# A change to a kernel

A Trainium2 kernel in Tile. Each change is traced through the code before it is run; then its result is given, and at the end why.

## The inputs

From the reference program:

~~~python
D_MODEL = 2048
BATCH = 1
SEQ = 256
DEPTH = 2
MIX_WIDTH = D_MODEL
GLA_HEADS = 8
GLA_DV = (MIX_WIDTH // 2) // GLA_HEADS
GLA_DK = GLA_DV // 2
GLA_GATE_RANK = 16
GLA_GATE_TAU = 16.0
GLA_CHUNK = 64
SB_HEADS = 8
SB_DH = (MIX_WIDTH // 2) // SB_HEADS
SB_BLOCK = 128
D_FF = 4 * D_MODEL
EPS = 1e-6
COL_SIZES = (
    GLA_HEADS * GLA_DK,
    GLA_HEADS * GLA_DK,
    GLA_HEADS * GLA_DV,
    GLA_HEADS * GLA_DV,
    GLA_GATE_RANK,
    SB_HEADS * SB_DH,
    SB_HEADS * SB_DH,
    SB_HEADS * SB_DH,
)
D_IN = sum(COL_SIZES)
COL_SPLITS = tuple(int(v) for v in np.cumsum(COL_SIZES)[:-1])
kernel_name = "hybrid_gla_stickbreaking_parallel_heads"
_drawn_inputs = setup_inputs
def setup_inputs(seed: int = 0) -> dict:
    key = jax.random.key(seed)
    ks = jax.random.split(key, 16)
    f32 = jnp.float32
    nrm = lambda k, shape, s: jax.random.normal(k, shape, f32) * s
    gain = lambda k, shape: 1.0 + 0.02 * jax.random.normal(k, shape, f32)
    return {
        "x": jax.random.normal(ks[0], (BATCH, SEQ, D_MODEL), f32),
        "attn_norm": gain(ks[1], (DEPTH, D_MODEL)),
        "w_in": nrm(ks[2], (DEPTH, D_MODEL, D_IN), D_MODEL ** -0.5),
        "w_gate_up": nrm(ks[3], (DEPTH, GLA_GATE_RANK, GLA_HEADS * GLA_DK), GLA_GATE_RANK ** -0.5),
        "b_gate": nrm(ks[4], (DEPTH, GLA_HEADS * GLA_DK), 0.1),
        "gla_out_norm": gain(ks[5], (DEPTH, GLA_DV)),
        "sb_q_norm": gain(ks[6], (DEPTH, SB_DH)),
        "sb_k_norm": gain(ks[7], (DEPTH, SB_DH)),
        "sb_out_norm": gain(ks[8], (DEPTH, SB_DH)),
        "w_o": nrm(ks[9], (DEPTH, MIX_WIDTH, D_MODEL), MIX_WIDTH ** -0.5),
        "mlp_norm": gain(ks[10], (DEPTH, D_MODEL)),
        "w_up": nrm(ks[11], (DEPTH, D_MODEL, D_FF), D_MODEL ** -0.5),
        "w_down": nrm(ks[12], (DEPTH, D_FF, D_MODEL), D_FF ** -0.5),
    }
def setup_inputs(seed=0):
    import zlib
    import numpy as np
    out = dict(_drawn_inputs(seed))
    spreads = {}
    factors = {'b_gate': 2.973,
     'gla_out_norm': 6.064,
     'sb_q_norm': 7.746,
     'sb_k_norm': 8.0,
     'sb_out_norm': 3.82}
    for name, (base, spread) in spreads.items():
        noise = np.random.default_rng([zlib.crc32(name.encode()), seed]).standard_normal(out[name].shape)
        drawn = base * np.exp(spread * noise) if base else spread * noise
        out[name] = __import__('jax').numpy.asarray(drawn.astype(out[name].dtype))
    for name, factor in factors.items():
        out[name] = (out[name] * factor).astype(out[name].dtype)
    return out
~~~

## The kernel

This version passes the check below. Parts that the changes do not touch are left out, as marked.

~~~python
import heapq
import math
from contextlib import ExitStack, nullcontext
import concourse.bass as bass
import concourse.tile as tile
from concourse import mybir
from concourse._compat import with_exitstack
from concourse.masks import make_identity
F32 = mybir.dt.float32
F32R = mybir.dt.float32r
BF16 = mybir.dt.bfloat16
AF = mybir.ActivationFunctionType
ALU = mybir.AluOpType
AX = mybir.AxisListType
P = 128
EPS = 1e-6
WARM0, WARM1 = 8, 13
T2 = 5
FAST = (1, 3, 5, 6)
EACH = [0, 0, 1, 1, 1, 1, 2, 3, 3, 3, 3, 2, 5, 5, 5, 5, 4, 6, 6, 6, 6, 4, 7, 7], FAST, (2, 4)
FEWER = [0, 0, 1, 1, 1, 1, 2, 3, 3, 3, 3, 2, 5, 5, 4, 6, 6, 6, 6, 4, 7, 7], (1, 3, 6), (2, 4)
FAST_OF = {"sxh": (0, 1, 3, 5, 6), "sx": FAST}
TWO_WAYS = (("sxh", 0),)
O0 = [4, 4, 5, 6, 6, 5, 7, 0, 0, 0, 0, 7, 1, 1, 1, 1, 2, 2, 2, 2, 3, 3], (0, 1, 2), (5, 7)
O1 = [4, 4, 5, 0, 0, 0, 0, 5, 6, 1, 1, 1, 1, 6, 2, 2, 2, 2, 7, 7, 3, 3], (0, 1, 2), (5, 6)
SEEDED = (("down", 0), ("down", 1), ("o", 1))
MORE = [0, 0, 0, 0, 2, 1, 1, 1, 1, 2, 3, 3, 3, 3, 4, 5, 5, 5, 5, 4, 6, 6, 6, 6, 7, 7], (0, 1, 3, 5, 6), (2, 4)
OWN = {("up", 0): MORE, ("up", 0, 0): EACH}
CAST, AHEAD_BY = 3, 1
RING, LOWS, ADDS, RAWS = 5, 4, 2, 3
BIG = ("up", "down", "iv", "ik", "iq")
DEPTH = 2
D = 2048
T = 256
NT = T // P
KT = D // P
DFF = 4 * D
H = 8
DK = 64
DV = 128
CHUNK = 64
RANK = 16
GATE_TAU = 16.0
NEG = -1e30
C_GQ, C_GK, C_GV, C_GG = 0, 512, 1024, 2048
C_LR = 3072
C_SQ, C_SK, C_SV = 3088, 4112, 5136
AHEAD = {"iv": C_SV, "ik": C_SK, "iq": C_GQ}
class Plan:
    GAP = 0.06
    class Piece:
        def __init__(self, engine, length, fn, deps, lag, take, sure, give):
            self.engine, self.length, self.fn, self.lag = engine, length, fn, lag
            self.take, self.sure, self.give = take, sure, give
            self.deps = deps
            self.users = []
            self.after = []
    def __init__(self):
        self.pieces = []
    def add(self, engine, length, fn, *deps, lag=0.0, take=0, sure=0, give=0):
        flat = []
        for d in deps:
            flat.extend(d if isinstance(d, (list, tuple)) else [d])
        self.pieces.append(Plan.Piece(engine, length, fn, [d for d in flat if d], lag, take, sure, give))
        return self.pieces[-1]
    def run(self):
        for p in self.pieces:
            p.deps = p.deps + p.after
            for d in p.deps:
                d.users.append(p)
        t = 0.0
        for p in self.pieces:
            if p.engine == "PE":
                p.due = t
                t += p.length
        wait = {p: len(p.deps) for p in self.pieces}
        topo = [p for p in self.pieces if not p.deps]
        for p in topo:
            for u in p.users:
                wait[u] -= 1
                if not wait[u]:
                    topo.append(u)
        assert len(topo) == len(self.pieces)
        for p in reversed(topo):
            if p.engine != "PE":
                p.due = min([u.due for u in p.users], default=t) - p.length - p.lag - self.GAP
        line = {e: [p for p in self.pieces if p.engine == e] for e in ("PE", "SP", "POOL")}
        free = dict.fromkeys(("PE", "SP", "POOL", "DVE", "ACT"), 0.0)
        left = {p: len(p.deps) for p in self.pieces}
        at = dict.fromkeys(self.pieces, 0.0)
        ready = {"DVE": [], "ACT": []}
        order, events, count = [], [], 0
        left_tiles, sure = T2, 0
        for p in self.pieces:
            if not p.deps:
                events.append((0.0, count, p, 0))
                count += 1
        came = set()
        while events:
            now, _, p, give = heapq.heappop(events)
            left_tiles += give
            sure -= give
            if p is not None:
                if p.engine in ready:
                    heapq.heappush(ready[p.engine], (p.due, count, p))
                else:
                    came.add(p)
                count += 1
            for e in free:
                if free[e] > now + 1e-9:
                    continue
                if e in ready:
                    can = [
                        r for r in ready[e]
                        if not r[2].take or left_tiles > 1 or left_tiles and sure + r[2].sure
                    ]
                    if not can:
                        continue
                    p = min(can)[2]
                    ready[e].remove(min(can))
                    heapq.heapify(ready[e])
                    left_tiles -= p.take
                    sure += p.sure
                elif line[e] and line[e][0] in came:
                    p = line[e].pop(0)
                else:
                    continue
                order.append(p)
                free[e] = now + p.length
                heapq.heappush(events, (free[e], count, None, p.give))
                count += 1
                for u in p.users:
                    at[u] = max(
                        at[u], free[e] + p.lag + (0.0 if u.engine == e else self.GAP)
                    )
                    left[u] -= 1
                    if not left[u]:
                        heapq.heappush(events, (at[u], count, u, 0))
                        count += 1
        assert len(order) == len(self.pieces)
        for p in order:
            if p.fn:
                p.fn()
        return max(free.values())
@with_exitstack
def trunk_kernel(
    ctx: ExitStack,
    tc: tile.TileContext,
    x,
    attn_norm,
    w_in,
    w_gate_up,
    b_gate,
    gla_out_norm,
    sb_q_norm,
    sb_k_norm,
    sb_out_norm,
    w_o,
    mlp_norm,
    w_up,
    w_down,
    out,
):
    nc = tc.nc
    PSUM = bass.MemoryType.PSUM
    uid = [0]
    def nm(s):
        uid[0] += 1
        return f"{s}_{uid[0]}"
    cpool = ctx.enter_context(tc.tile_pool(name="const", bufs=1, side="right"))
    xpool = ctx.enter_context(tc.tile_pool(name="resid", bufs=1, side="right"))
    apool = ctx.enter_context(tc.tile_pool(name="acts", bufs=17))
    ppool = ctx.enter_context(tc.tile_pool(name="parts", bufs=4))
    wpool = ctx.enter_context(tc.tile_pool(name="weights", bufs=3, side="right"))
    tpool = ctx.enter_context(tc.tile_pool(name="temps", bufs=2, side="right"))
    spool = ctx.enter_context(tc.tile_pool(name="stats", bufs=6, side="right"))
    pools = {}
    scopes = {}
    def open_scope(space, **want):
        if space in scopes:
            scopes.pop(space).close()
        es = scopes[space] = ExitStack()
        for key, bufs in want.items():
            pools[key] = es.enter_context(
                tc.tile_pool(
                    name=nm(key), bufs=bufs, reuse_waits="tile",
                    **({"space": PSUM} if space == "psum" else {}),
                )
            )
    ctx.callback(lambda: [scopes.pop(k).close() for k in ("psum", "sbuf")])
    def act_tile(dt, shape=(P, 4, T)):
        return apool.tile(list(shape), dt, tag="act", name=nm("act"))
    def ps_tile():
        return pools["ps"].tile([P, 512], F32, tag="ps", name=nm("ps"))
    def acc_tile():
        return pools["acc"].tile([P, 2, 512], F32, tag="acc", name=nm("acc"))
    MLP = ("whi5", "dlo", "sxh", "sx", "ts", "raw2", "chi", "sxk", "sxhk")
    ATT = ("wg", "ident16", "mask16", "tri", "nones", "gmask", "reset", "v4", "lr", "lrT", "ha", "hh", "hl", "hA", "on", "dec", "S", "kdz", "row", "bc", "eg")
    MANUAL = {mybir.EngineType.PE, mybir.EngineType.DVE, mybir.EngineType.Activation}
    def tmp(tag, shape, dt=F32, bufs=2):
        pool = pools["att"] if tag in ATT else pools["mlp"] if tag in MLP else tpool
        return pool.tile(list(shape), dt, tag=tag, name=nm(tag), bufs=bufs)
    def att_psum():
        open_scope("psum", acc=2, ps=4)
    def new_bank(m):
        return pools["m"].tile([P, 512], F32, tag=f"m{m}", name=nm(f"m{m}_"))
    unused = {}
    def mlp_psum(first):
        order = (1, 6, 5, 7) if first else (5, 7, 1, 6)
        open_scope("psum", m=1)
        unused.update((m, new_bank(m)) for m in (*order, 2, 4, 3, 8))
    def bank(m):
        return unused.pop(m, None) or new_bank(m)
    att_psum()
    def stat(n):
        return spool.tile([P, n], F32, tag=f"st{n}", name=nm("st"))
    def f32(ap):
        return ap.bitcast(F32)
    nc.scalar.preload_act_table_set("natural_log_exp_and_others")
    ident = cpool.tile([P, P], F32, name="ident")
    make_identity(nc, ident)
    kdz = {}
    kc = {}
    def new_kdz():
        kdz["t"] = tmp("kdz", [P, 3, 512], bufs=1)
        nc.gpsimd.memset(kdz["t"], 0.0)
    def build_constants():
        for key, shape, dt in (
            ("ident16", (P, P), BF16), ("mask16", (P, P), BF16), ("tri", (P, P), F32R),
            ("nones", (P, P), F32R), ("gmask", (P, CHUNK), F32), ("reset", (P, T), F32),
        ):
            kc[key] = tmp(key, shape, dt, bufs=1)
        ident16, mask16, tri, nones, gmask, reset = (
            kc[k] for k in ("ident16", "mask16", "tri", "nones", "gmask", "reset")
        )
        nc.vector.tensor_copy(ident16, ident)
        nc.gpsimd.memset(mask16, 0.0)
        nc.gpsimd.affine_select(
            out=mask16, in_=mask16, compare_op=ALU.is_gt, fill=NEG,
            base=0, pattern=[[1, P]], channel_multiplier=-1,
        )
        tri_f, nones_f = (tmp("t2", [P, 512], bufs=T2)[:, :P] for _ in range(2))
        nc.gpsimd.memset(tri_f, -1.0)
        nc.gpsimd.affine_select(
            out=tri_f, in_=tri_f, compare_op=ALU.is_ge, fill=0.0,
            base=0, pattern=[[-1, P]], channel_multiplier=1,
        )
        nc.vector.tensor_copy(tri, tri_f)
        nc.gpsimd.memset(nones_f, -1.0)
        nc.vector.tensor_copy(nones, nones_f)
        nc.gpsimd.memset(gmask, 1.0)
        for half in range(2):
            nc.gpsimd.affine_select(
                out=gmask[half * CHUNK : (half + 1) * CHUNK, :],
                in_=gmask[half * CHUNK : (half + 1) * CHUNK, :],
                compare_op=ALU.is_ge, fill=0.0,
                base=0, pattern=[[1, CHUNK]], channel_multiplier=-1,
            )
        nc.gpsimd.memset(reset, 1.0)
        nc.gpsimd.memset(
            reset.rearrange("p (n c) -> p n c", c=CHUNK)[:, :, 0:1], 0.0
        )
        new_kdz()
    NA = KT * DEPTH
    NB = NA + 4 * DEPTH
    graw = {}
    gcol = [cpool.tile([P, NA], F32, name="gcol_a"), cpool.tile([P, NB], F32, name="gcol_b")]
    cols = {}
    def load_gains(b, srcs):
        r = 0
        graw[b] = tmp("t2", [P, 512], bufs=T2)[: (NA, NB)[b], :P]
        for key, src, n in srcs:
            nc.sync.dma_start(
                graw[b][r : r + DEPTH * n, :], src.rearrange("l (k p) -> (l k) p", p=P)
            )
            cols[key] = (b, r, n)
            r += DEPTH * n
    def turn_gains(b):
        n = (NA, NB)[b]
        pg = ps_tile()
        nc.tensor.transpose(pg[:, :n], graw[b], ident[:n, :n])
        return nc.vector.tensor_copy(gcol[b], pg[:, :n]).ins
    def gain(key, l, k=0):
        b, r0, n = cols[key]
        c = r0 + l * n + k
        return gcol[b][:, c : c + 1]
    def load_gate_up(l):
        kc["wg"] = tmp("wg", [RANK + 1, 512], bufs=1)
        nc.sync.dma_start(kc["wg"][0:RANK], w_gate_up[l])
        nc.sync.dma_start(kc["wg"][RANK : RANK + 1], b_gate[l : l + 1, :])
    gqk = cpool.tile([P, DEPTH], F32, name="gqk")
    def load_small():
        load_gains(1, (
            ("sq", sb_q_norm, 1), ("sk", sb_k_norm, 1), ("mlp", mlp_norm, KT),
            ("gla", gla_out_norm, 1), ("so", sb_out_norm, 1),
        ))
    def finish_small():
        turn_gains(1)
        rq, rk = cols["sq"][1], cols["sk"][1]
        nc.vector.scalar_tensor_tensor(
            gqk, gcol[1][:, rq : rq + DEPTH], 1.0 / math.sqrt(DV),
            gcol[1][:, rk : rk + DEPTH], ALU.mult, ALU.mult,
        )
    xb = [xpool.tile([P, NT, 512], F32, name=f"xb{n}") for n in range(4)]
    xv = x.rearrange("b (t p) d -> p (b t) d", p=P)
    ov = out.rearrange("b (t p) d -> p (b t) d", p=P)
    def load_x(n, parts=1):
        w = 512 // parts
        for i in range(parts):
            c = n * 512 + i * w
            nc.sync.dma_start(xb[n][:, :, i * w : (i + 1) * w], xv[:, :, c : c + w])
    clock = [0]
    held = []
    newest = {}
    def after(n, fn):
        held.append((clock[0] + n, fn))
    def tick():
        clock[0] += 1
        due = [h for h in held if h[0] <= clock[0]]
        for h in due:
            held.remove(h)
        with ExitStack() as es:
            for ins in newest.values():
                es.enter_context(tc.issue_after(ins))
            for h in due:
                h[1]()
    def inv_rms_parts(ss, n, width):
        v, y, t, t2, rr = stat(n), stat(n), stat(n), stat(n), stat(n)
        def mean():
            nc.vector.tensor_scalar(v, ss, 1.0 / width, EPS, ALU.mult, ALU.add)
        def root():
            nc.scalar.activation(y, v, AF.Ln)
            nc.scalar.activation(y, y, AF.Exp, scale=-0.5)
        def step():
            nc.vector.tensor_tensor(t, y, y, ALU.mult)
            nc.vector.scalar_tensor_tensor(t2, t, -0.5, v, ALU.mult, ALU.mult)
            nc.vector.scalar_tensor_tensor(rr, t2, 1.5, y, ALU.add, ALU.mult)
        return rr, (mean, root, step)
    def inv_rms(ss, n, width):
        rr, parts = inv_rms_parts(ss, n, width)
        for part in parts:
            part()
        return rr
    class Operand:
        def __init__(self):
            self.t = {}
            self.x = {}
        def pair(self, i):
            self.t[i] = act_tile(F32R, (P, 2, 2, T))
            return self.t[i]
        def parts(self, k):
            t = self.t[k // 2]
            return t[:, k % 2, 0, :], t[:, k % 2, 1, :]
        def both(self, k):
            return self.t[k // 2][:, k % 2].rearrange("p a t -> p (a t)")
    def fast(i):
        return i in FAST
    def forms(op, i, t, tag):
        both = (tag, i) in TWO_WAYS
        keep = tag is None or both
        e = []
        todo = []
        def sums():
            a11, a21, a12, a22 = (t[:, k, r * P : (r + 1) * P] for k in range(2) for r in range(2))
            n = 4 if keep else 3
            e.append(tmp("t2", [P, 512], bufs=T2)[:, : n * P].rearrange("p (k c) -> p k c", c=P))
            s = e[0][:, 3, :] if keep else a21
            nc.vector.tensor_tensor(e[0][:, 2, :], a21, a11, ALU.subtract)
            nc.vector.tensor_tensor(s, a21, a22, ALU.subtract)
            nc.vector.tensor_tensor(e[0][:, 0, :], a11, s, ALU.subtract)
            nc.vector.tensor_tensor(e[0][:, 1, :], a12, e[0][:, 0, :], ALU.subtract)
        def high():
            if e:
                if both:
                    op.x[i] = tmp(tag + "k", [P, 4, 2, P], F32R, bufs=1)
                elif keep:
                    op.x[i] = act_tile(F32R, (P, 4, 2, P))
                else:
                    op.x[i] = tmp(tag, [P, 3, 2, P], F32R, bufs=len(FAST))
                todo.append((op.x[i], e[0]))
            if i not in op.t:
                todo.append((op.pair(i), t))
            for d, src in todo:
                nc.scalar.activation(d[:, :, 0, :], src, AF.Copy)
        def low():
            for d, src in todo:
                nc.vector.tensor_tensor(d[:, :, 1, :], src, f32(d[:, :, 0, :]), ALU.subtract)
        return sums, high, low
    def operand_parts(op, n, h2, key, l, place):
        i = 2 * n + h2
        got = []
        def turn():
            pt = place()
            for j in range(2):
                for tt in range(NT):
                    c = (2 * h2 + j) * P
                    nc.tensor.transpose(
                        pt[:, j * T + tt * P : j * T + (tt + 1) * P],
                        xb[n][:, tt, c : c + P], ident,
                    )
            got.extend((pt[:, j * T : (j + 1) * T], gain(key, l, 2 * i + j)) for j in range(2))
        def high():
            d = op.pair(i)
            for j, (src, g) in enumerate(got):
                his.append(
                    nc.scalar.activation(d[:, j, 0, :], src, AF.Copy, scale=g).ins
                )
        def low():
            d = op.t[i]
            for j, (src, g) in enumerate(got):
                nc.vector.scalar_tensor_tensor(
                    d[:, j, 1, :], src, g, f32(d[:, j, 0, :]), ALU.mult, ALU.subtract
                )
        def scaled(t=None):
            t = tmp("t2", [P, 2, T], bufs=T2) if t is None else t
            for j, (src, g) in enumerate(got):
                nc.scalar.activation(t[:, j, :], src, AF.Copy, scale=g)
            return t
        return turn, high, low, scaled
    turned0 = {}
    def norm_operand(op, n, key, l, between=None):
        both = [operand_parts(op, n, h2, key, l, ps_tile) for h2 in range(2)]
        got = None
        if between:
            for part in both:
                part[0]()
            got = between()
        for h2, (turn, high, low, scaled) in enumerate(both):
            i = 2 * n + h2
            if not between:
                turn()
            high()
            if between and h2:
                st["second"] = low
            else:
                low()
            if fast(i):
                k = FAST.index(i)
                if k % 2 == 0:
                    turned0["t"] = act_tile(F32, (P, 2, 2, T))
                turned0[i] = turned0["t"][:, k % 2]
                after(1, lambda scaled=scaled, i=i: scaled(turned0[i]))
        return got
    def norm_squares(n, ssq):
        for tt in range(NT):
            junk = tmp("t2", [P, 512], bufs=T2)
            nc.scalar.activation(
                junk, xb[n][:, tt, :], AF.Square, accum_out=ssq[:, tt, n : n + 1]
            )
    def norm_finish(ssq):
        tot = stat(NT)
        nc.vector.tensor_reduce(tot, ssq, AX.X, ALU.add)
        return inv_rms(tot, NT, D)
    def new_ssq():
        return spool.tile([P, NT, 4], F32, tag="ssq", name=nm("ssq"), bufs=2)
    def wait_on_x(n):
        pw = ps_tile()
        for _ in range(n):
            nc.tensor.transpose(pw[:, :P], ident, ident)
    def row_of(col):
        pb = ps_tile()
        for tt in range(NT):
            w = tmp("bc", [P, P], bufs=1)
            nc.gpsimd.tensor_copy(w, col[:, tt : tt + 1].to_broadcast([P, P]))
            nc.tensor.transpose(pb[:, tt * P : (tt + 1) * P], w, ident)
        row = tmp("row", [P, T], bufs=2)
        nc.vector.tensor_copy(row, pb[:, :T])
        return row
    def weight_parts(w2d, r0, c0, kt, width, fine=False, halves=1, order=lambda k: None):
        full = 2048 // kt
        raw = wpool.tile([P, kt, full], F32, tag="raw", name=nm("raw"))
        src = w2d[r0 : r0 + kt * P, c0 : c0 + width].rearrange("(k p) n -> p k n", p=P)
        step = 1 if fine else kt // halves
        for s in range(0, kt, step):
            nc.sync.dma_start(raw[:, s : s + step, :width], src[:, s : s + step, :])
        for s in range(2):
            hk = kt // 2
            hi = ppool.tile([P, hk, full], F32R, tag="whi", name=nm("whi"), bufs=4)
            lo = ppool.tile([P, hk, full], F32R, tag="wlo", name=nm("wlo"), bufs=4)
            step = 1 if fine else hk
            for q in range(0, hk, step):
                r = raw[:, s * hk + q : s * hk + q + step, :width]
                h = hi[:, q : q + step, :width]
                dep = order(s * hk + q)
                with tc.issue_after(dep) if dep else nullcontext():
                    newest["hi"] = nc.scalar.activation(h, r, AF.Copy).ins
                with tc.issue_after(st["first"]) if fine else nullcontext():
                    newest["lo"] = nc.vector.tensor_tensor(
                        lo[:, q : q + step, :width], r, f32(h), ALU.subtract
                    ).ins
            yield hi, lo
    def unit(op, w2d, row0, c0, width, groups=(0, 1, 2, 3), hooks={}, fine=0, split=False, order=lambda i, k: None):
        acc = acc_tile()
        ng = len(groups)
        def mm(g, s, j, whi, wlo, tt):
            k = 4 * g + 2 * s + j
            first = g == groups[0] and s == 0 and j == 0
            last = g == groups[-1] and s == 1 and j == 1
            xh, xl = op.parts(k)
            sl = slice(tt * P, (tt + 1) * P)
            o = acc[:, tt, :width]
            nc.tensor.matmul(o, xh[:, sl], whi[:, j, :width], start=first, stop=False)
            nc.tensor.matmul(o, xh[:, sl], wlo[:, j, :width], start=False, stop=False)
            st["mm"] = nc.tensor.matmul(
                o, xl[:, sl], whi[:, j, :width], start=False, stop=last
            ).ins
        def prep(i):
            return weight_parts(
                w2d, row0 + 4 * groups[i] * P, c0, 4, width, fine=i < fine,
                halves=2 if fine else 1, order=lambda k: order(i, k),
            )
        ahead = None
        for i, g in enumerate(groups):
            parts = ahead or prep(i)
            if (fine and not ahead) or (split and i == ng - 1):
                parts = list(parts)
            if split and i == ng - 1:
                for tt in range(NT):
                    for s in range(2):
                        for j in range(2):
                            mm(g, s, j, *parts[s], tt)
                continue
            for s, (whi, wlo) in enumerate(parts):
                for j in range(2):
                    for tt in range(NT):
                        mm(g, s, j, whi, wlo, tt)
                tick()
                if (i, s) in hooks:
                    hooks[(i, s)]()
                if fine and s == 0 and i + 1 < ng:
                    ahead = list(prep(i + 1))
        return acc
    def unit_t(op, w2d, c0):
        acc = acc_tile()
        for g in range(2):
            for s, (whi, wlo) in enumerate(weight_parts(w2d, 8 * g * P, c0, 8, 256)):
                for j in range(4):
                    k = 8 * g + 4 * s + j
                    xh, _ = op.parts(k)
                    for f in range(2):
                        sl = slice(f * P, (f + 1) * P)
                        nc.tensor.matmul(
                            acc[:, f, :], whi[:, j, sl], op.both(k),
                            start=(k == 0), stop=False, skip_group_check=True,
                        )
                        nc.tensor.matmul(
                            acc[:, f, T:], wlo[:, j, sl], xh,
                            start=False, stop=(k == KT - 1), skip_group_check=True,
                        )
                tick()
        return acc
    def join(acc):
        t = tmp("t2", [P, 2, T], bufs=T2)
        nc.scalar.activation(t, acc[:, :, T:], AF.Copy)
        nc.vector.tensor_tensor(t, acc[:, :, :T], t, ALU.add)
        return t
    def head_sums(ss, src, nh):
        sq = tmp("t2", [P, 512], bufs=T2)
        nc.scalar.activation(sq[:, : nh * P], src, AF.Square)
        nc.vector.tensor_reduce(
            ss, sq[:, : nh * P].rearrange("p (h d) -> p h d", d=P), AX.X, ALU.add
        )
    def mul_heads(dst, src, rr, nh):
        nc.vector.tensor_tensor(
            dst.rearrange("p (h d) -> p h d", d=P),
            src.rearrange("p (h d) -> p h d", d=P),
            rr.unsqueeze(2).to_broadcast([P, nh, P]),
            ALU.mult,
        )
    def sb_qk(acc, c, nh, h0, rst, scale, dst, wait, nat=None):
        w = nh * P
        made = nat is None
        nat = act_tile(F32, (P, NT, 512)) if made else nat
        ss = stat(NT * nh)
        def part(tt):
            if made:
                nc.scalar.activation(
                    nat[:, tt, :w], acc[:, tt, c : c + w], AF.Copy, scale=rst[:, tt : tt + 1]
                )
            head_sums(ss[:, tt * nh : (tt + 1) * nh], nat[:, tt, :w], nh)
        def finish():
            part(1)
            rr = inv_rms(ss, NT * nh, P)
            for tt in range(NT):
                mul_heads(
                    nat[:, tt, :w], nat[:, tt, :w], rr[:, tt * nh : (tt + 1) * nh], nh
                )
# ... lines 588 to 605 left out
    def sb_scores(qT, kT, h):
# ... lines 607 to 622 left out
        W = 3 * T
# ... lines 624 to 635 left out
    def sb_weights(za, zb, sph, spl):
# ... lines 637 to 646 left out
        A = tmp("hA", [P, 3 * T], bufs=1)
# ... lines 648 to 663 left out
    def norm_pair(po, o=None):
        o = tmp("on", [P, 512], bufs=2) if o is None else o
        nc.scalar.activation(o, po, AF.Copy)
        ss = stat(4)
        head_sums(ss, o, 4)
        mul_heads(o, o, inv_rms(ss, 4, P), 4)
        return o
    def to_operand(op, i, o, gcol):
        pt = ps_tile()
        for b in range(4):
            nc.tensor.transpose(
                pt[:, b * P : (b + 1) * P], o[:, b * P : (b + 1) * P], ident
            )
        s = pt.rearrange("p (h t) -> p h t", t=T)
        d = op.pair(i)
        nc.scalar.activation(d[:, :, 0, :], s, AF.Copy, scale=gcol)
        nc.vector.scalar_tensor_tensor(
            d[:, :, 1, :], s, gcol, f32(d[:, :, 0, :]), ALU.mult, ALU.subtract
        )
    def values(acc, v):
        for tt in range(NT):
            nc.scalar.activation(
                v[:, tt, :], acc[:, tt, :], AF.Copy, scale=st["rst"][:, tt : tt + 1]
            )
        return v
    def layer_units(l):
        units = []
        if l >= 0:
            units = [("g", 0, 0), ("o", 0, 0), ("o", 0, 1)]
            units += [(k, q, n2) for q in range(4) for k in ("up", "down") for n2 in range(2)]
        if l + 1 < DEPTH:
            units += [(kind, 0, 0) for kind in AHEAD]
        return units
    natural = {}
    def ordered(l, units, hT, rst, ug, gates_t, mixed=None, ons=None):
# ... lines 699 to 708 left out
        LAND = 7.0
        ADD = 6.0
        def combine(dst, a, b, op=ALU.add):
            nc.vector.tensor_tensor(dst, a, b, op)
        def vector(dst, a, b, *deps, op=ALU.add):
            return add("DVE", V1, lambda: combine(dst(), a(), b(), op), *deps)
        def unit_order(u):
            kind, q, n2 = units[u]
            if kind == "g":
                return [i // 2 for i in range(8)], (), ()
            if kind == "o":
                return (O0, O1)[n2]
            if u and units[u - 1][0] == "down" and kind == "iv":
                return FEWER
            return OWN.get((kind, n2, q), OWN.get((kind, n2), EACH))
        def added(u, j):
            return j in unit_order(u)[2]
        def step_banks(u, j, is_fast):
            kind = units[u][0]
            if kind == "g":
                return (1, 6), (1, 6)
            if added(u, j) and not by_columns(u, j):
                return ((2, 4, 3, 8),) * 2
            return ((2, 3), (5, 7), (1, 6), (4,)) if is_fast else ((2, 4), (3, 8))
# ... lines 733 to 737 left out
        before = [add("PE", 12 * MM, None) for _ in range(RING)]
# ... lines 739 to 742 left out
        def copy_first(tt):
            nc.scalar.activation(
                gates_t[0][:, tt, :], ug[:, tt, :], AF.Copy,
                scale=1.0 if l < 0 else rst[:, tt : tt + 1],
            )
            if tt:
                mlp_psum(l > 0)
        def squares(n, ss):
            return add(
                "ACT", 2 * A1, lambda: norm_squares(n, ss), x_done[n], take=1, sure=1, give=1
            )
        def norm_end(sq, ss):
            tot = stat(NT)
            rr, (mean, root, step) = inv_rms_parts(tot, NT, D)
            def total():
                nc.vector.tensor_reduce(tot, ss, AX.X, ALU.add)
                mean()
            a = add("DVE", 0.3, total, sq)
            b = add("ACT", 0.6, root, a)
            return rr, add("DVE", 0.4, step, b)
# ... lines 763 to 772 left out
            def part(k):
                if not box:
                    box.extend(f())
                box[k]()
# ... lines 777 to 784 left out
        def turned(n, h2, m, op, key, ll, sums=False):
            turn, high, low, scaled = operand_parts(op, n, h2, key, ll, lambda: bank(m))
            i = 2 * n + h2
            a = add("PE", 4 * TR, turn, x_done[n], free[m])
            if sums and i in (FAST if op is hT else FAST_OF["sxh"]):
                box = []
                b = add("ACT", A1, lambda: box.append(scaled()), a, take=1)
                free[m] = [b]
                return made(
                    lambda: forms(op, i, box[0], None if op is hT else "sxh"), True, True, b
                )
            b = add("ACT", A1, high, a)
# ... lines 797 to 815 left out
        def load(u, i):
            box = []
            x = len(raws)
            def fn():
                if x % RAWS >= 3:
                    box.append(tmp("raw2", [P, 2, 1024], bufs=RAWS - 3))
                else:
                    box.append(wpool.tile([P, 2, 1024], F32, tag="raw", name=nm("raw")))
                dst, src = box[0], weights(u, i)
                if units[u][0] == "g":
                    dst = dst.rearrange("p k (c n) -> p (k c) n", c=2)
                nc.sync.dma_start(dst, src)
# ... lines 828 to 833 left out
        def by_columns(u, i):
            order = unit_order(u)[0]
            return added(u, i) and i in (order[0], order[-1])
        def high_tile():
            if RING > 4 and len(whi) % RING == 0:
                return lambda: tmp("whi5", [P, 2, 512], F32R, bufs=1)
            return lambda: ppool.tile([P, 2, 512], F32R, tag="whi", name=nm("whi"), bufs=4)
# ... lines 841 to 844 left out
            def flat(key):
                t = box[key].rearrange("p c n -> p (c n)")
                return t.rearrange("p (k n) -> p k n", k=src.shape[1])
            def held_tile():
                box["h"] = tmp("chi", [P, 2, 512], F32R, bufs=CAST)
                nc.scalar.activation(box["h"][:, 0, :1], ident[:, :1], AF.Copy)
            def high():
                if "h" not in box:
                    box["h"] = tmp("chi", [P, 2, 512], F32R, bufs=CAST)
                nc.gpsimd.dma_start(flat("h"), src)
            def negated():
                box["l"] = tmp("dlo", [P, 2, 512], F32R, bufs=ADDS)
                nc.scalar.activation(box["l"], f32(box["h"]), AF.Copy, scale=-1.0)
            def add_weights():
                nc.gpsimd.dma_start(flat("l"), src, accum_op=ALU.add)
# ... lines 860 to 871 left out
            def rest():
                m = add("ACT", A2, negated, h, dlo[-ADDS] if len(dlo) >= ADDS else [])
                dlo.append(users[1])
                got[2] = add("POOL", 1.0, add_weights, m, lag=ADD)
            late.append(rest)
            return got
        def parts(src, readers, deps, n=2):
            box = {}
            new_high = high_tile()
            def high():
                box["h"] = new_high()
                nc.scalar.activation(box["h"][:, :n], src(), AF.Copy)
            def low():
                box["l"] = ppool.tile([P, 2, 512], F32R, tag="wlo", name=nm("wlo"), bufs=LOWS)
                nc.vector.tensor_tensor(
                    box["l"][:, :n], src(), f32(box["h"][:, :n]), ALU.subtract
                )
# ... lines 889 to 900 left out
        chi, late, made_halves, started = [], [], {}, {}
# ... lines 902 to 907 left out
        def halves(u, k):
            at = [e[:2] for e in every].index((u, k))
            for v, i, j, s in every[: at + AHEAD_BY + 1]:
                if (v, i) not in made_halves:
                    made_halves[v, i] = rounded(v, j, s)
            if at + AHEAD_BY >= len(every):
                while late:
                    late.pop(0)()
            return made_halves[u, k]
# ... lines 917 to 919 left out
            def blk(k, tt):
                sl = slice(tt * P, (tt + 1) * P)
                return lambda: (op.t[j][:, k, 0, sl], op.t[j][:, k, 1, sl])
# ... lines 923 to 935 left out
        def steps(u, j, is_fast, r, ld, readers):
            kind, q, _ = units[u]
            op = {"g": hT_now, "o": mixed, "up": hm, "down": up.get(q)}.get(kind, hT)
            def blk(k, tt, j=j):
                sl = slice(tt * P, (tt + 1) * P)
                return lambda: (op.t[j][:, k, 0, sl], op.t[j][:, k, 1, sl])
            if kind == "g":
# ... lines 943 to 948 left out
                return
            kept = kind in AHEAD or ({"up": "sxh", "down": "sx"}.get(kind), j) in TWO_WAYS
            def ext(i):
                return lambda: (op.x[j][:, i, 0, :], op.x[j][:, i, 1, :])
            def row(k):
                return r()[:, k, :].rearrange("p (c n) -> p c n", c=2)
# ... lines 955 to 961 left out
            def w(k, c):
                return lambda: r()[:, k, c * 512 : (c + 1) * 512]
            def first():
                box["13"] = tmp("ts", [P, 2, 512], bufs=1)
                ends = r().rearrange("p k (c n) -> p (k c) n", c=2)[:, ::3, :]
                combine(box["13"], ends, w(0, 1)().unsqueeze(1).to_broadcast([P, 2, 512]))
# ... lines 968 to 999 left out
        def bk(m):
            return lambda: banks[m]
# ... lines 1002 to 1008 left out
            def dw():
                return box["w"]
            def copy():
                box["w"] = tmp("t2", [P, 512], bufs=T2)
                nc.scalar.activation(box["w"], banks[1], AF.Copy)
# ... lines 1014 to 1027 left out
            def store(c, tt):
                if end:
                    n = 2 * n2 + c
                    nc.sync.dma_start(ov[:, tt, n * 512 : (n + 1) * 512], xb[n][:, tt, :])
            def half(c, p):
                got = []
                for tt, (m, dst) in enumerate((((2, x11), (4, x21)), ((3, x12), (8, x22)))[c]):
                    def fn(m=m, dst=dst, tt=tt):
                        combine(dst(), banks[m], dst())
                        store(c, tt)
                    free[m] = [add("DVE", V1, fn, p[m], box["s"][2 * c + tt] if end else [])]
                    got += [*free[m], box["s"][2 * c + tt]]
                x_done[2 * n2 + c] = got
            return sums, half
        def seed(m, x):
            banks[m] = bank(m)
            nc.scalar.activation(banks[m], x(), AF.Copy)
# ... lines 1045 to 1055 left out
            def dw():
                return box["w"]
            def new_dw():
                box["w"] = tmp("t2", [P, 512], bufs=T2)
                combine(box["w"], banks[6], x11(), ALU.subtract)
            def sums(p):
                c = add(
                    "ACT", A1, lambda: nc.scalar.activation(x11(), banks[1], AF.Copy),
                    p[1], seeds[2],
                )
                w = add("DVE", V1, new_dw, c, p[6], take=1, sure=1)
                a = vector(x12, bk(5), dw, w, p[5], seeds[3])
                b = vector(dw, bk(7), dw, a, p[7])
                d = vector(x22, bk(5), dw, b, p[5], seeds[8])
                free.update({1: [c], 6: [w], 5: [a, d], 7: [b]})
                box["s"] = (c, b, a, d)
# ... lines 1072 to 1074 left out
                    def fn(m=m, dst=dst, tt=tt):
                        if m == 4:
                            combine(dst(), banks[m], dw(), ALU.subtract)
                        else:
                            combine(dst(), banks[m], dst())
                        if end:
                            n = 2 * n2 + c
                            nc.sync.dma_start(ov[:, tt, n * 512 : (n + 1) * 512], xb[n][:, tt, :])
# ... lines 1083 to 1087 left out
        def up_tail(u):
            kind = units[u][0]
            box = {}
            def y(h, tt):
                return lambda: box[h][:, tt, :]
            def copy():
                box[0], box[1] = act_tile(F32, (P, NT, 512)), act_tile(F32, (P, NT, 512))
                nc.scalar.activation(box[0][:, 0, :], banks[1], AF.Copy)
            def new_dw():
                box["w"] = tmp("t2", [P, 512], bufs=T2)
                combine(box["w"], banks[6], box[0][:, 0, :], ALU.subtract)
            def sums(p):
                c = add("ACT", A1, copy, p[1])
                w = add("DVE", V1, new_dw, c, p[6], take=1, sure=1)
                a = vector(y(1, 0), bk(5), lambda: box["w"], w, p[5])
                b = vector(y(0, 1), bk(7), lambda: box["w"], w, a, p[7])
                b.give = 1
                d = vector(y(1, 1), bk(5), y(0, 1), b, p[5])
                free.update({1: [c], 6: [w], 5: [a, d], 7: [b]})
                box["s"] = (c, b, a, d)
# ... lines 1108 to 1117 left out
                    def relu(tt=tt):
                        nc.scalar.activation(
                            box[h][:, tt, :], box[h][:, tt, :],
                            AF.Relu if into else AF.Copy,
                            scale=(rr if into else st["rst"])[:, tt : tt + 1],
                        )
# ... lines 1124 to 1128 left out
                    def turn_one(i=i, m=m):
                        pt = box["p", h, i] = bank(m)
                        for j in range(2):
                            for tt in range(NT):
                                c = (2 * i + j) * P
                                nc.tensor.transpose(
                                    pt[:, j * T + tt * P : j * T + (tt + 1) * P],
                                    box[h][:, tt, c : c + P], ident,
                                )
                    def square(i=i):
                        box["t", h, i] = tmp("t2", [P, 2, T], bufs=T2)
                        nc.scalar.activation(
                            box["t", h, i].rearrange("p j t -> p (j t)"),
                            box["p", h, i], AF.Square,
                        )
# ... lines 1144 to 1159 left out
                def logs(gx=gx, box=box):
                    box.append(tmp("t2", [P, 512], bufs=T2))
                    nc.scalar.activation(box[0], gx(), AF.Abs)
                    nc.scalar.activation(box[0], box[0], AF.Exp, scale=-1.0)
                    nc.scalar.activation(box[0], box[0], AF.Ln, bias=1.0)
                def least(gx=gx, box=box):
                    nc.vector.scalar_tensor_tensor(
                        box[0], gx(), 0.0, box[0], ALU.min, ALU.subtract
                    )
# ... lines 1169 to 1180 left out
                def gated(e=e, hp=hp):
                    o4 = ons[e].rearrange("p (h t d) -> p h t d", h=2, t=NT)
                    for tt in range(NT):
                        c = hp * 2 * P
                        nc.vector.tensor_tensor(
                            o4[:, :, tt, :], o4[:, :, tt, :],
                            gates_t[g][:, tt, c : c + 2 * P].rearrange("p (h d) -> p h d", d=P),
                            ALU.mult,
                        )
                m = (5, 7)[hp]
                box = []
                def turn(e=e, m=m, box=box):
                    pt = bank(m)
                    for b in range(4):
                        nc.tensor.transpose(
                            pt[:, b * P : (b + 1) * P], ons[e][:, b * P : (b + 1) * P], ident
                        )
                    box.append(pt.rearrange("p (h t) -> p h t", t=T))
                gcol = gain("gla", l)
                def high(e=e, box=box):
                    nc.scalar.activation(
                        mixed.pair(e)[:, :, 0, :], box[0], AF.Copy, scale=gcol
                    )
                def low(e=e, box=box):
                    d = mixed.t[e]
                    nc.vector.scalar_tensor_tensor(
                        d[:, :, 1, :], box[0], gcol, f32(d[:, :, 0, :]), ALU.mult, ALU.subtract
                    )
                def scaled(box=box):
                    box.append(tmp("t2", [P, 2, T], bufs=T2))
                    nc.scalar.activation(box[1], box[0], AF.Copy, scale=gcol)
                a = add("DVE", 0.7, gated, ends)
                turns.append((g, 4 * TR, turn, a, m, e, high, low, scaled, box))
        def turn_gated():
            g, cost, turn, a, m, e, high, low, scaled, box = turns.pop(0)
            p = add("PE", cost, turn, a, free[m])
            if e in O0[1] + O1[1]:
                b = add("ACT", A1, scaled, p, take=1)
                free[m] = [b]
                done["o", 0, e] = made(lambda: forms(mixed, e, box[1], "sx"), True, True, b)
            else:
                b = add("ACT", A1, high, p)
                done["o", 0, e] = add("DVE", 0.7, low, b)
                free[m] = [b, done["o", 0, e]]
        def g_tail(p):
            gates_t.append(None)
            def copy(tt, m):
                if tt == 0:
                    gates_t[1] = act_tile(F32, (P, NT, 512))
                nc.scalar.activation(
                    gates_t[1][:, tt, :], banks[m], AF.Copy, scale=rst[:, tt : tt + 1]
                )
# ... lines 1233 to 1329 left out
    def next_x(n):
        load_x(n)
        with tc.issue_after(st["mm"]):
            norm_operand(hT, n, "attn", 0)
    for n, at in ((1, (0, 0)), (2, (0, 1)), (3, (1, 1))):
        hooks[at] = lambda n=n: next_x(n)
    for n in range(4):
        after((3, 5, 6, 7)[n], lambda n=n: norm_squares(n, ssq_first))
    def opening(i, k):
        if (i, k) == (0, 1):
            with tc.issue_after(newest["lo"]):
                st["second"]()
        return his[4 * i + (3 if i else max(1, k))]
    u0 = unit(hT, w_in[0], 0, C_GV, 512, hooks=hooks, fine=1, order=opening)
    natural["gv"] = act_tile(F32, (P, NT, 512))
    assert not held
    ordered(-1, layer_units(-1), hT, None, u0, [natural["gv"]])
    for l in range(DEPTH):
# ... lines 1348 to 1360 left out
            def scores(hp):
                state[hp] = sb_scores(qT[g], kT[g], 2 * hp)
                after(3, lambda: weights(hp))
            def weights(hp):
                state[hp] = sb_weights(*state[hp])
                after(1, lambda: outs(hp))
            def outs(hp):
                po = ps_tile()
                for j in range(2):
                    sb_out(po, j, state[hp], v, 2 * hp + j)
                o = norm_pair(po)
                after(3, lambda: to_operand(mixed, 4 + 2 * g + hp, o, gain("so", l)))
# ... lines 1373 to 1375 left out
        def keys(g, wait):
            kT[g] = act_tile(F32)
            sb_qk(None, 0, 4, 0, rst, None, kT[g], wait, natural["ik"][g])
        after(2, lambda: keys(0, 5))
        ua = unit(hT, wl, 0, C_LR, RANK + 2 * P)
        lr = tmp("lr", [P, NT, RANK], bufs=1)
        for tt in range(NT):
            nc.vector.tensor_scalar(
                lr[:, tt, :], ua[:, tt, :RANK], rst[:, tt : tt + 1], None, ALU.mult
            )
        qT[0] = act_tile(F32)
        sb_qk(ua, RANK, 2, 0, rst, gqk[:, l : l + 1], qT[0], 5)
        gt = {}
        def gate_rows():
            lrT = tmp("lrT", [RANK + 1, T], bufs=1)
            nc.gpsimd.memset(lrT, 1.0)
            plr = ps_tile()
            for tt in range(NT):
                nc.tensor.transpose(plr[:RANK, tt * P : (tt + 1) * P], lr[:, tt, :], ident)
            nc.vector.tensor_copy(lrT[:RANK, :], plr[:RANK, :T])
            gt["lrT"] = lrT
# ... lines 1397 to 1420 left out
            def fl(t):
                return t[:, bs, :].rearrange("p e t -> p (e t)")
# ... lines 1423 to 1435 left out
        def turned_pair(part, b):
            nat, pt = natural["iq"][part], ps_tile()
            for f in range(2):
                for tt in range(NT):
                    c = (2 * b + f) * P
                    nc.tensor.transpose(
                        pt[:, f * T + tt * P : f * T + (tt + 1) * P],
                        nat[:, tt, c : c + P], ident,
                    )
            return pt.rearrange("p (f t) -> p f t", t=T), slice(2 * b, 2 * b + 2)
        def gla_queries(b):
            t, bs = turned_pair(0, b)
            z = act_tile(F32, (P, 2, 2, T))
            nc.gpsimd.memset(z[0:DK, :, 1, :], 0.0)
            nc.gpsimd.memset(z[DK:P, :, 0, :], 0.0)
            for half in range(2):
                ps = slice(half * DK, (half + 1) * DK)
                nc.vector.scalar_tensor_tensor(
                    z[ps, :, half, :], t[ps], DK ** -0.5, gt["e"][0][ps, bs, :],
                    ALU.mult, ALU.mult,
                )
            qz.append(z)
        def gla_keys(b):
            t, bs = turned_pair(1, b)
            for e in gt["e"][1:]:
                nc.vector.tensor_tensor(e[:, bs, :], t, e[:, bs, :], ALU.mult)
        def value_tile():
            return tmp("v4", [P, NT, 512], bufs=2)
# ... lines 1464 to 1473 left out
        uq = unit(hT, wl, 0, C_SQ + 512, 512)
        qT[1] = act_tile(F32)
        sb_qk(uq, 0, 4, 0, rst, gqk[:, l : l + 1], qT[1], 3)
        sb_heads(1, sv[1], (6, 10) if l else (4, 7))
        dec = gt["dec"]
        ke, kd = gt["e"][1:]
        def turn_k(tt):
            pk = ps_tile()
            for e in range(4):
                nc.tensor.transpose(
                    pk[:, e * P : (e + 1) * P], kd[:, e, tt * P : (tt + 1) * P], ident
                )
            for half in range(2 - tt):
                ps = slice(half * CHUNK, (half + 1) * CHUNK)
                nc.vector.tensor_copy(kdz["t"][ps, 2 * tt + half, :], pk[ps, :])
# ... lines 1489 to 1491 left out
        def gla_pair(e, v, vc):
            pu = ps_tile()
            S = tmp("S", [P, 3, P], bufs=3)
# ... lines 1495 to 1531 left out
        def gla_out(e, v, vc, S, sc):
            po = ps_tile()
            def out(j, tt):
                return po[:, (2 * j + tt) * P : (2 * j + tt + 1) * P]
# ... lines 1536 to 1549 left out
            if e % 2 == 0:
                ons["t", e // 2] = act_tile(F32, (P, 2, 512))
            ons[e] = norm_pair(po, ons["t", e // 2][:, e % 2, :])
        for g in range(2):
# ... lines 1554 to 1561 left out
        ug = unit(hT, wl, 0, C_GG, 512)
        gates_t = [act_tile(F32, (P, NT, 512))]
        assert not held
        hT = ordered(l, layer_units(l), hT, rst, ug, gates_t, mixed, ons)
_INS = [
# ... lines 1567 to 1569 left out
_OUTS = [((1, 256, 2048), "float32")]
def build(shapes):
    import concourse.bacc as _bacc
    import numpy as _np
    from concourse import mybir as _mybir
    nc = _bacc.Bacc("TRN2", target_bir_lowering=False, num_devices=1)
    args = []
    for name in _INS:
        shape, dtype = shapes[name]
        args.append(
            nc.dram_tensor(
                f"in_{name}_dram", shape, _mybir.dt.from_np(dtype), kind="ExternalInput"
            ).ap()
        )
    for i, (shape, dtype) in enumerate(_OUTS):
        dt = _mybir.dt.from_np(_np.dtype(dtype))
        args.append(nc.dram_tensor(f"out_{i}_dram", shape, dt, kind="ExternalOutput").ap())
    with tile.TileContext(nc) as tc:
        trunk_kernel(tc, *args)
    return nc
def kernel(**inputs):
    import numpy as _np
    from concourse.bass_utils import run_bass_kernel_spmd as _run
    arrays = {f"in_{n}_dram": _np.ascontiguousarray(inputs[n]) for n in _INS}
    nc = build({n: (arrays[f"in_{n}_dram"].shape, arrays[f"in_{n}_dram"].dtype) for n in _INS})
    r = _run(nc, [arrays], core_ids=[0])
    return r.results[0]["out_0_dram"]
~~~

## The check

Each version is built for the chip and then run in the instruction-level simulator with its race detector on. The run must end, and the outputs must be finite and agree with the reference within bounds. A version can fail by a data race, a semaphore race, a deadlock, NaN or inf, wrong values, a read of memory that it has not written, or a refusal by the build. The simulator fills memory that was never written with NaN and refuses most reads of bytes that still belong to an earlier tile. Tile gives a tile its slot at its first write; tiles of one tag take their slots in the order in which the code first writes them, while other ready work may be reordered; a deadlock over slots is found when the kernel is built. The race detector takes semaphore waits and drains, with what follows from them, as order. Queue order serves between TensorE's matmuls and transposes, except in the row-tile case below; on another engine it does not order a compute instruction's write after an earlier compute instruction's read, whatever the distance. It also counts as data races, when nothing orders them, two engines on one PSUM bank and 32-partition quadrant, reads included; two matmuls from different row tiles of one tiling mode into one bank and quadrant; and two Pool instructions in which different Q7 cores both read or both write the same 16 partitions, the cores being counted from each operand's start partition. A wait on an engine's compute instruction covers its earlier compute instructions. Most reads of SBUF or PSUM bytes last written under another tensor's name are refused, padding included.

## Change 1, to the kernel above

~~~diff
--- before.py
+++ after.py
@@ -169,7 +169,7 @@
         return f"{s}_{uid[0]}"
     cpool = ctx.enter_context(tc.tile_pool(name="const", bufs=1, side="right"))
     xpool = ctx.enter_context(tc.tile_pool(name="resid", bufs=1, side="right"))
-    apool = ctx.enter_context(tc.tile_pool(name="acts", bufs=17))
+    apool = ctx.enter_context(tc.tile_pool(name="acts", bufs=15))
     ppool = ctx.enter_context(tc.tile_pool(name="parts", bufs=4))
     wpool = ctx.enter_context(tc.tile_pool(name="weights", bufs=3, side="right"))
     tpool = ctx.enter_context(tc.tile_pool(name="temps", bufs=2, side="right"))
~~~

### Trace

1. The single hunk changes `apool`, name "acts", from `bufs=17` to `bufs=15`. It touches only tag "act", used by `act_tile`. Every printed shape is 4 KiB per partition: (P,4,T), (P,2,2,T), (P,NT,512), (P,4,2,P) and (P,2,512). No bank, semaphore, index or operand changes.

2. Space. The pool shrinks by 2 x 4 KiB = 8 KiB per partition. Nothing grows, so no space refusal can arise from this hunk.

3. Could fewer slots corrupt data? A tile gets its slot at its first write, and that write waits for the release of the slot's earlier tile, so a shortage delays a write and never overwrites a live tile. The remaining question is whether that delay can be endless, which needs a count of tiles that are live together.

4. First trips. `norm_operand` runs for n = 0..3, and `high()` calls `op.pair(i)` for i = 0..7: 8 tiles for `hT`. `turned0["t"] = act_tile(...)` is made where `k % 2 == 0`, with FAST = (1,3,5,6), so k = 0 and 2: 2 tiles. Then `natural["gv"] = act_tile(F32, (P, NT, 512))` is passed as `gates_t[0]` and written by `copy_first`. Live: 8 + 2 + 1 = 11.

5. `ordered(-1, ...)` has `layer_units(-1)` = iv, ik, iq. For a fast i, `forms` with tag None has `keep` true and `both` false, so it takes `op.x[i] = act_tile(F32R, (P, 4, 2, P))`: 4 tiles for i = 1, 3, 5, 6. Live with `turned0`: 15, which just fits. The caller for layer -1 is in left-out lines, but `steps` states `kept = kind in AHEAD or ...`, and `ext` reads `op.x[j]` for these kinds, so the four tiles exist under these names.

6. When do those tiles end? `hT.t` is read again in layer 0 by `unit(hT, wl, 0, C_LR, ...)`, the C_SQ unit and the C_GG unit, so all 8 last beyond this phase. `hT.x` is read in every AHEAD unit: iv, ik and iq each have groups 1, 3, 5, 6 in their order (EACH or FEWER). The four x tiles therefore last into iq. `turned0` ends once the forms are made, returning 2.

7. Middle trip, the tail of iv. `copy()` makes `box[0], box[1] = act_tile(...), act_tile(...)`, 2 tiles. Live: hT 8, x 4, gv 1, iv 2 = 15. This fits when `turned0` is gone. These boxes are the natural tiles: `relu` rewrites them in place with `AF.Copy` and `st["rst"]`, and later code reads `natural["ik"][g]` and `natural["iq"][part]` with g and part 0 and 1. The line that stores them is left out, but both indices are read, so two tiles per kind persist.

8. The tail of ik. `copy()` needs a slot for `box[0]` and `sums` needs one for `box[1]`: 16 and 17. This is exactly the old count. With 15, the first write of ik's `box[0]` waits for one of hT.t, gv, x or iv. The hT.t tiles wait for layer 0. gv is a gated-attention value needed in layer 0. The x tiles need iq's matmuls. Iq's matmuls on fast groups need bank 1, and `free.update({1: [c], ...})` makes bank 1 free only through c, the very copy that waits.

9. Does an escape exist through iv? If the left-out code reads the iv tiles only in layer 0's attention, which the sb heads call for, they come after iq. Layer 0's units also allocate `acc` PSUM after this phase, on banks that iq uses. Could part of x be released before bank 1 is next needed in iq? EACH starts 0,0,1,1,1,1, and x[3], x[5], x[6] are read later, and x[1]'s fast products include bank pair (1, 6). No whole set of readers ends before bank 1 is needed.

10. Independent check at layer 0's start: hT 8, gv 1, iv 2, ik 2, iq 2 = 15. `kT[g] = act_tile(F32)` is then written from `natural["ik"][0]`, and `qT[0]` is another. Both come before the readers that would free queries, values or hT. That is 16 or 17 again, so the shortage is met a second time even if the first were eased; the precise release of iv lies in left-out lines.

11. Weighing. No race, value fault or unwritten read follows from the slot count, since waits guard reuse. The fault is a circular slot wait: ik's tail copy waits for tiles whose last readers wait on that copy through bank 1. It follows from allocation order and not from chance timing. The forecast is a deadlock, found when the kernel is built.

Verdict before the run: it deadlocks (chance of passing: 4 in 100).

### Result

The version deadlocked.

~~~text
DeadlockException: Deadlock detected!
Tile act_216_1072 (needed by I-1074, InstActivation from kernel.py::1095) is waiting for a slot of tag 'act' of pool 'acts' (bufs=15); all of that tag's slots are held by act_100_519, act_10_127, act_114_587, act_128_655, act_144_734, act_145_735, act_20_185, act_22_195, act_29_231, act_31_241, act_41_294, act_43_304, act_55_382, act_86_446, act_9_122.
Tile raw_222_1096 (needed by I-1097, InstDMACopy from kernel.py::827) is waiting for a slot of tag 'raw' of pool 'weights' (bufs=3); all of that tag's slots are held by raw_199_987, raw_208_1031, raw_215_1067.
Tile chi_254_1252 (needed by I-1253, InstDMACopy from kernel.py::854) is waiting for a slot of tag 'chi' of pool 'mlp_56' (bufs=3); all of that tag's slots are held by chi_196_977, chi_209_1039, chi_223_1104.
Tile m2__229_1142 (needed by I-1143, InstMatmult from kernel.py::993) is waiting for a slot of tag 'm2' of pool 'm_75' (bufs=1); all of that tag's slots are held by m2__156_803.
If the tiles on a line above must be live at the same time, raise bufs= for their tag or give some of them another tag.
  line 1594, in kernel: nc = build({n: (arrays[f"in_{n}_dram"].shape, arrays[f"in_{n}_dram"].dtype) for n in _INS})
  line 1587, in build: with tile.TileContext(nc) as tc:
~~~

## Why change 1 failed

Another version passed the same check. Against the failing version:

~~~diff
--- before.py
+++ after.py
@@ -25,6 +25,7 @@
 O1 = [4, 4, 5, 0, 0, 0, 0, 5, 6, 1, 1, 1, 1, 6, 2, 2, 2, 2, 7, 7, 3, 3], (0, 1, 2), (5, 6)
 SEEDED = (("down", 0), ("down", 1), ("o", 1))
 MORE = [0, 0, 0, 0, 2, 1, 1, 1, 1, 2, 3, 3, 3, 3, 4, 5, 5, 5, 5, 4, 6, 6, 6, 6, 7, 7], (0, 1, 3, 5, 6), (2, 4)
+SPARE = ("sxh",)
 OWN = {("up", 0): MORE, ("up", 0, 0): EACH}
 CAST, AHEAD_BY = 3, 1
 RING, LOWS, ADDS, RAWS = 5, 4, 2, 3
@@ -169,7 +170,7 @@
         return f"{s}_{uid[0]}"
     cpool = ctx.enter_context(tc.tile_pool(name="const", bufs=1, side="right"))
     xpool = ctx.enter_context(tc.tile_pool(name="resid", bufs=1, side="right"))
-    apool = ctx.enter_context(tc.tile_pool(name="acts", bufs=15))
+    apool = ctx.enter_context(tc.tile_pool(name="acts", bufs=17))
     ppool = ctx.enter_context(tc.tile_pool(name="parts", bufs=4))
     wpool = ctx.enter_context(tc.tile_pool(name="weights", bufs=3, side="right"))
     tpool = ctx.enter_context(tc.tile_pool(name="temps", bufs=2, side="right"))
@@ -372,7 +373,10 @@
         def high():
             if e:
                 if both:
-                    op.x[i] = tmp(tag + "k", [P, 4, 2, P], F32R, bufs=1)
+                    if tag in SPARE:
+                        op.x[i] = act_tile(F32R, (P, 4, 2, P))
+                    else:
+                        op.x[i] = tmp(tag + "k", [P, 4, 2, P], F32R, bufs=1)
                 elif keep:
                     op.x[i] = act_tile(F32R, (P, 4, 2, P))
                 else:
~~~

The message stops at an ACT copy needing `act_216_1072` while 15 tiles hold all slots. By line position that copy is `nc.scalar.activation(box[0][:, 0, :], banks[1], AF.Copy)` in `up_tail`. The count matches the code at layer -1: eight `hT` pairs, `natural["gv"]`, four `op.x[i]` tiles (`keep` true, FAST has four entries) and iv's `box[0], box[1]`. The adjacent names `act_144_734` and `act_145_735` likely are iv's pair, so the waiting tile likely is ik's `box[0]`. It would be the sixteenth, its `box[1]` the seventeenth.

None of the 15 can leave. The x tiles still feed iq's fast steps, and the rest serve layer 0. The message also shows a matmul waiting for `m2`, held by `m2__156_803`. Likely this is iq's first step: group 0 is not fast and `step_banks` gives it banks 2 and 4. Bank 2's release goes through ik's tail, whose `half` is partly left out. The `raw` and `chi` waits are likely downstream.

The deciding rule, from the message, is that a first write waits until a slot of its tag is released. `bufs=17` in the repair restores the two missing slots and cures the cycle. `SPARE` and the `sxh` branch move another tile into "acts" and free no slot of that pool.

On a chip. The build stops while the instructions are being ordered, so no program exists and nothing reaches a chip.

The trace in hindsight. Steps 7 and 8 decided it: 8 + 4 + 1 + 2 = 15, then ik's copy asks for the sixteenth. The message's fifteen holders and the copy's position confirm this. Step 6 is false in "(EACH or FEWER)": at layer -1 iv has u = 0, so `if u and ...` fails and all three units use EACH; FEWER's fast set (1, 3, 6) would not read x[5]. Step 8 closed the cycle through bank 1; the message shows `m2`, and EACH begins with the non-fast group 0. The bank 1 dependence stands in the code, but was not shown as the first block. Step 10 rested on left-out lines of `sb_qk` and guessed the release of the natural tiles; a second shortage at 15 is not run. The passing version, with 17, has no such deadlock. Step 8 also assumed gv's later reader unseen.

To carry over. When a tag's `bufs` is lowered, list the tiles of that tag alive at each new first write, by phase. If the count exceeds the slots, check whether any holder's last reader can run without that write.
